# A change to a kernel

A Trainium2 kernel in raw Bass. Each change is traced through the code before it is run; then its result is given, and at the end why.

## The inputs

From the reference program:

~~~python
D_MODEL = 1024
BATCH = 1
SEQ = 512
DEPTH = 1
CHUNK = 64
D_MIX = D_MODEL
D_SSM = D_MIX // 2
D_ATT = D_MIX - D_SSM
SSM_GROUP = 16
N_SSM_GROUPS = D_SSM // SSM_GROUP
SSM_STATE = 64
HEAD_DIM = 64
N_HEADS = D_ATT // HEAD_DIM
LEFT_CHUNKS = 8
BAND = (LEFT_CHUNKS + 1) * CHUNK
MAX_REL = 128
D_FF = -(-8 * D_MODEL // (3 * 256)) * 256
D_IN = D_SSM + 3 * D_ATT
EPS = 1e-6
DT_MIN = 1e-3
DT_MAX = 1e-1
DEPTH_2 = 4
N_MIXERS = 3
SB_HEAD_DIM = 128
SB_HEADS = D_MODEL // SB_HEAD_DIM
DIFF_HALF_DIM = 128
DIFF_HEADS = D_MODEL // (2 * DIFF_HALF_DIM)
MEM_HEAD_DIM = 64
MEM_HEADS = 4
MEM_LEN = 256
MEM_WIDTH = MEM_HEADS * MEM_HEAD_DIM
MIX_WIDTH = D_MODEL
IN_WIDTH = 3 * MIX_WIDTH + MEM_WIDTH
OUT_IN_WIDTH = MIX_WIDTH + MEM_WIDTH
CONV_WIDTH = 3
D_FF_2 = -(-8 * D_MODEL // (3 * 256)) * 256
BLOCK_Q = 128
N_DIFF = (DEPTH_2 + 1) // 3
N_CONV = DEPTH_2 // 3
NORM_EPS = 1e-6
HEAD_NORM_EPS = 1e-5
LAMBDA_STD = 0.1
_drawn_inputs = setup_inputs
def setup_inputs(seed=0):
    out = dict(first_inputs(seed))
    for name, value in second_inputs(seed + 1).items():
        if name != "x":
            out[name + "_2"] = value
    return out
def setup_inputs(seed=0):
    import zlib
    import numpy as np
    out = dict(_drawn_inputs(seed))
    spreads = {}
    factors = {'ssm_lam_re': 8.0,
     'ssm_b_glu': 6.737,
     'lam_k1_2': 8.0,
     'g_diff_head_2': 4.678,
     'g_mem_2': 8.0,
     'g_final_2': 2.741}
    for name, (base, spread) in spreads.items():
        noise = np.random.default_rng([zlib.crc32(name.encode()), seed]).standard_normal(out[name].shape)
        drawn = base * np.exp(spread * noise) if base else spread * noise
        out[name] = __import__('jax').numpy.asarray(drawn.astype(out[name].dtype))
    for name, factor in factors.items():
        out[name] = (out[name] * factor).astype(out[name].dtype)
    return out
~~~

## The kernel

This version passes the check below. Parts that the changes do not touch are left out, as marked.

~~~python
import math
from contextlib import ExitStack
import concourse.bass as bass
from concourse import mybir
F32 = mybir.dt.float32
F32R = mybir.dt.float32r
ALU = mybir.AluOpType
ACT = mybir.ActivationFunctionType
AX = mybir.AxisListType
P = 128
T = 512
TT = T // P
D = 1024
KD = D // P
FF = 2816
KF = FF // P
DS = 512
GRP, HG, NS = 32, 16, 64
# ... lines 19 to 21 left out
NL = 4
NH2, DH2 = 8, 128
MEM, MH, MD = 256, 4, 64
WIN2 = 3 * D + MH * MD
KO = (D + MH * MD) // P
BANK = 512
UNIT = 2048
NEG, BIG = -1e30, 3e38
EPS, HEPS = 1e-6, 1e-5
U_IN1, U_GLU, U_OUT1 = 0, 8, 9
U_GU1 = U_OUT1 + 4
# ... lines 33 to 39 stand in the diff
ZQ = {0: 0, 2: 128, 3: 512, 1: 1024}
ZW = 1280
def wk(j):
    return T - P * j
def wq(i):
# ... lines 45 to 47 left out
C_CONV = 126
# ... lines 49 to 60 left out
def loop(eng, n, body, peel=1):
    for i in range(peel):
        body(i)
    if n > peel:
        with eng.Fori(peel, n) as i:
            body(i)
def build(nc, A, out, ext_dram):
    with ExitStack() as ctx:
        sems = {}
        def S(name):
            if name not in sems:
                sems[name] = ctx.enter_context(nc.semaphore(name))
            return sems[name]
        top = [1152]
        def at(name, offset, shape, dt=F32):
            return nc.alloc_sbuf_tensor_at(name, shape, dt, offset=offset)
        def place(nbytes):
            o = top[0]
            top[0] += (nbytes + 31) // 32 * 32
            return o
        x = at("x", place(KD * T * 4), [P, KD, T])
        H0 = place(2 * KD * T * 4)
        hh = at("hh", H0, [P, KD, T], F32R)
        hl = at("hl", H0 + KD * T * 4, [P, KD, T], F32R)
        A0 = place(KF * 2 * T * 4)
        act2 = at("act2", A0, [P, KF, 2, T], F32R)
        raw = at("raw", place(2 * UNIT * 4), [P, 2, UNIT])
        whi = at("whi", place(2 * UNIT * 4), [P, 2, UNIT], F32R)
        wlo = at("wlo", place(2 * UNIT * 4), [P, 2, UNIT], F32R)
        KV0 = place(2 * NL * 2 * MEM * 4)
        km = at("km", KV0, [P, NL, 2, MEM])
        vm = at("vm", KV0 + NL * 2 * MEM * 4, [P, NL, 2, MEM])
        GS0 = place(2 * T * 4)
        gs = at("gs", GS0, [P, 2, T])
        mq = at("mq", GS0, [P, 2, T])
        US0 = place(2 * T * 4)
# ... lines 97 to 103 stand in the diff
        negones = at("negones", place(P * 4), [P, P], F32R)
        mask = at("mask", place(P * 4), [P, P])
        cap = at("cap", place(P * 4), [P, P])
        cols = at("cols", place(152 * 4), [P, 152])
        rstdc = at("rstdc", place(TT * 4), [P, TT])
        sd = at("sd", place(TT * 4), [P, TT])
        epsc = at("epsc", place(4), [P, 1])
        hepsc = at("hepsc", place(4), [P, 1])
        mx = at("mx", place(32), [P, 2, 4])
        ngm = at("ngm", place(2 * 16), [P, 2, 4])
        sums = at("sums", place(2 * 16), [P, 2, 4])
        rec = at("rec", place(2 * 16), [P, 2, 4])
# ... lines 116 to 132 left out
        q2 = at("q2", QKV2, [P, 8, T])
        k2 = at("k2", QKV2 + 16384, [P, 8, T])
        v2 = at("v2", QKV2 + 32768, [P, TT, D])
        vf = at("vf", QKV2 + 32768, [P, 8, T])
# ... lines 137 to 140 left out
        ps = ctx.enter_context(nc.psum_tensor("ps", [P, 8 * BANK], F32))
        def bank(b, w=BANK, off=0):
            return ps[:, b * BANK + off:b * BANK + off + w]
        def col(c, n=1):
            return cols[:, c:c + n]
# ... lines 146 to 151 left out
        w_in2 = [A["w_in_2"][l].rearrange("(k p) n -> p k n", p=P) for l in range(NL)]
# ... lines 153 to 157 left out
        hi_made, lo_made, unit_used = S("hi_made"), S("lo_made"), S("unit_used")
        acc_free = S("acc_free")
# ... lines 160 to 163 left out
        mix_hi, mix_ready = S("mix_hi"), S("mix_ready")
        const_step, const_ready = S("const_step"), S("const_ready")
        G_GU1, G_KV, G_L0 = 8, 30, 38
        def g_in(l):
            return G_L0 + 35 * l
        def g_gu(l):
# ... lines 170 to 175 stand in the diff
        rows_a = at("rows_a", KV0 + 8192, [P, P])
        rows_b = at("rows_b", KV0 + 8192 + 512, [P, P])
        rows_s = at("rows_s", KV0 + 8192 + 1024, [P, 3, P])
        craw = at("craw", KV0 + 8192 + 2560, [P, 2, 4, 2, NS])
        ext = at("ext", H0 + 32768 - 2560, [P, 640])
        ldt = at("ldt", KV0 + 8192 + 6656, [P, 2])
        bt = at("bt", GS0, [P, 4, 2, P])
        ct = at("ct", US0, [P, ST, 2, 32])
        pbuf = [at(f"pbuf{i}", H0 + 5120 * i, [P, ZW]) for i in range(2)]
# ... lines 185 to 193 left out
        gl = at("gl", H0 + 8192, [P, 4, T], F32R)
        sig = at("sig", H0 + 16384, [P, 4, T])
        ze = at("ze", H0, [P, ZW])
        zu = at("zu", H0 + 5120, [P, ZW])
        uh = [at(f"uh{i}", H0 + 10240 + 10240 * i, [P, ZW], F32R) for i in range(2)]
        ul = [at(f"ul{i}", H0 + 15360 + 10240 * i, [P, ZW], F32R) for i in range(2)]
        az = [at(f"az{i}", H0 + 10240 + 10240 * i, [P, ZW]) for i in range(2)]
        osq = [at(f"osq{i}", H0 + 20480 + 2048 * i, [P, T]) for i in range(2)]
        dbias = at("dbias", H0 + 24576, [P, T])
# ... lines 203 to 212 stand in the diff
        def bcl(ap2, n):
            m = ap2.shape[1]
            return ap2.rearrange("p (m a) -> p m a", a=1).broadcast_to([P, m, n])
        n_small = [0]
        LAMBDA_INIT = 0.8 - 0.6 * math.exp(-0.3)
        block = ctx.enter_context(nc.Block())
        @block.sync
        def _(sp):
            sp.dma_start(xtok[:, :, :], A["x"][0].rearrange("(t p) d -> p t d", p=P)).then_inc(S("x_loaded"), 16)
            def load(slot, kn, cn, src, need):
                dst = raw[:, slot, 0:kn * cn].rearrange("p (k n) -> p k n", n=cn)
                if need is not None:
                    sp.wait_ge(lo_made, need)
                sp.dma_start(dst, src).then_inc(loaded[slot], 16)
            def pair_loop(n, u0, kn, cn, src_of, peel=0, per=2):
                def turn(i):
                    where, need = [], []
                    for j in range(per):
                        w, k0, kk, c0, step = src_of(j)
                        where.append((w, k0, kk, c0 + step * i if isinstance(i, int) else sp.snap(i * step + c0)))
                        u = u0 + j
                        if isinstance(i, int):
                            v = u + per * i - 1
                            need.append(v if v > 0 else None)
                        else:
                            need.append(sp.snap(i * per + (u - 1)))
                    for j in range(per):
                        w, k0, kk, off = where[j]
                        load((u0 + j) % 2, kk, cn, w[:, k0:k0 + kk, bass.ds(off, cn)], need[j])
                loop(sp, n, turn, peel)
# ... lines 243 to 248 left out
            load(U_GLU % 2, 4, 512, w_glu[:, 0:4, :], U_GLU - 1)
            pair_loop(2, U_OUT1, KD, 256, lambda j: (w_out1, 0, KD, 256 * j, 512))
            def memory():
                sp.wait_ge(S("mix_ready"), 8)
                sp.dma_start(mtok[:, :, :], A["mem_2"][0].rearrange("(t p) d -> p t d", p=P)).then_inc(S("mem_loaded"), 16)
            swiglu(U_GU1, w_g1, 0, w_u1, 0, w_d1, memory)
            for l in range(NL):
                for j in range(2):
                    u = U_KV + 2 * l + j
# ... lines 258 to 265 stand in the diff
                sp.wait_ge(S("out_tile"), 2 * (t + 1))
                sp.dma_start(out[P * t:P * t + P, :], otok[:, t, :]).then_inc(S("stored"), 16)
            sp.wait_ge(S("stored"), 16 * TT)
        @block.gpsimd
        def _(pool):
            g = nc.gpsimd
            g.memset(ident[:, :], 0.0).then_inc(const_step, 1)
# ... lines 273 to 297 left out
            for t in range(ST + 1):
                if t < ST:
# ... lines 300 to 302 left out
                    g.tensor_tensor(sx[0][:, :], sm[0][:, :], sm[1][:, :], ALU.add).then_inc(S("ssm_x"), 1)
# ... lines 304 to 315 left out
        def _(act):
# ... lines 317 to 349 left out
            def ahead(u0, i=0, per=0, j=0):
                v = u0 + j + 2
                if isinstance(i, int):
                    v += per * i
                    if v < UNITS:
                        high(v % 2, 16 * (v // 2 + 1), v - 1)
                else:
                    high(v % 2, i * (8 * per) + 16 * (v // 2 + 1), i * per + (v - 1))
            def residual(r, tiles=range(KD)):
                for t in tiles:
                    n = KD * r + t
                    act.wait_ge(x_new, n + 1)
                    if has_h(r):
                        a.activation(hh[:, t, :], x[:, t, :], ACT.Identity,
                                     scale=col(gain_col(r) + t)).then_inc(h_hi, 1)
# ... lines 365 to 403 left out
            def hankel(h):
                src = bass.AP(tensor=ext_dram.tensor, offset=640 * h, ap=[[1, P], [1, T]])
# ... lines 406 to 417 left out
            for t in range(NH1 + 1):
                if t < NH1:
# ... lines 420 to 423 left out
                    for i in range(4):
                        z = pbuf[t % 2][:, ZQ[i]:ZQ[i] + wq(i)]
                        a.activation(z, z, ACT.Exp, bias=ngm[:, t % 2, i:i + 1],
                                     accum_out=sums[:, t % 2, i:i + 1]).then_inc(S("a1_exp"), 1)
# ... lines 428 to 438 left out
            for c in range(4):
                if c < 3:
                    act.wait_ge(S("glu_done"), c + 1)
                else:
                    act.wait_ge(unit_used, U_GLU + 1)
                a.activation(sig[:, c, :], bank(c), ACT.Sigmoid, bias=col(C_BGLU + c)).then_inc(S("sig"), 1)
            def half_norm(n, src):
                for c in range(4):
# ... lines 447 to 453 left out
                    a.activation(sqb[:, m % 2, :], src[:, c, :], ACT.Square).then_inc(S("hn_sq"), 1)
                act.wait_ge(S("hn_ssum"), n + 1)
                a.activation(rstd[:, :], bank(6), ACT.Sqrt, bias=epsc[:, :], scale=1.0 / DS).then_inc(S("hn_sd"), 1)
                for c in range(4):
                    m = 4 * n + c
                    act.wait_ge(S("hn_y"), m + 1)
                    slot = (4 if n == 0 else 0) + c
                    a.activation(act2[:, slot, 0, :], src[:, c, :], ACT.Copy).then_inc(mix_hi, 1)
# ... lines 462 to 466 left out
            def memory_norm():
                act.wait_ge(S("mem_loaded"), 16)
                for t in range(2):
                    a.activation(gs[:, :, :].rearrange("p a n -> p (a n)"), mtok[:, t, :], ACT.Square,
                                 accum_out=sums[:, 0, t:t + 1]).then_inc(S("mem_sq"), 1)
                    act.wait_ge(S("mem_sq"), t + 1)
                a.activation(rec[:, 0, 0:2], sums[:, 0, 0:2], ACT.Sqrt, bias=epsc[:, :], scale=1.0 / D).then_inc(S("mem_sd"), 1)
            swiglu(0, U_GU1, G_GU1, 1, memory_norm)
            for k in range(KD):
                act.wait_ge(S("mem_tr"), k + 1)
                a.activation(mh[:, k, :], bank(k, MEM), ACT.Identity, scale=col(C_MEM + k)).then_inc(S("mem_hi"), 1)
            norm(2)
# ... lines 479 to 499 stand in the diff
                    z = ps[:, 3 * BANK * (t % 2):3 * BANK * (t % 2) + ZW]
                    if t < NH2:
                        act.wait_ge(S("k_z"), n + 1)
                        if t:
# ... lines 504 to 506 left out
                        a.activation(ze[:, :], ze[:, :], ACT.Exp, scale=-1.0).then_inc(S("k_e"), 1)
                        act.wait_ge(S("k_e"), 3 * n + 2)
                        a.activation(ze[:, :], ze[:, :], ACT.Ln, bias=1.0).then_inc(S("k_e"), 1)
                    if 1 <= t <= NH2:
                        act.wait_ge(S("k_cap"), 2 * n)
                        a.activation(az[(t - 1) % 2][:, :], ps[:, 3 * BANK * ((t - 1) % 2):3 * BANK * ((t - 1) % 2) + ZW], ACT.Exp).then_inc(S("k_a"), 1)
                    if t < NH2:
# ... lines 514 to 516 left out
                        a.activation(uh[t % 2][:, :], zu[:, :], ACT.Copy).then_inc(S("k_uh"), 1)
                    if t >= 2:
                        act.wait_ge(S("k_o"), n - 1)
                        a.activation(act2[:, t - 2, 0, :], bank(6 + t % 2), ACT.Copy).then_inc(mix_hi, 1)
            def differential():
                act.wait_ge(S("d_lamsum"), 1)
                a.activation(lam[:, 2:4], bank(3, 2), ACT.Exp).then_inc(S("d_lamexp"), 1)
                for hd in range(4):
                    for c in range(2):
                        m = 2 * hd + c
                        act.wait_ge(S("d_ngm"), m + 1)
                        for i in range(4):
                            z = pbuf[c][:, ZQ[i]:ZQ[i] + wq(i)]
                            a.activation(z, z, ACT.Exp, bias=ngm[:, c, i:i + 1],
                                         accum_out=sums[:, c, i:i + 1]).then_inc(S("d_exp"), 1)
                    act.wait_ge(S("d_tr"), hd + 1)
                    a.activation(ptb[0][:, :], ps[:, 3 * BANK:3 * BANK + ZW], ACT.Copy).then_inc(S("d_pt"), 1)
                    act.wait_ge(S("d_pv"), hd + 1)
                    for d in range(2):
                        a.activation(osq[d][:, :], bank(6 + d), ACT.Square).then_inc(S("d_sq"), 1)
                    act.wait_ge(S("d_ssum"), hd + 1)
                    a.activation(ors[:, :], bank(3), ACT.Sqrt, bias=hepsc[:, :], scale=1.0 / 256).then_inc(S("d_sd"), 1)
# ... lines 539 to 566 stand in the diff
                    residual(4 + 2 * l, (2 * p, 2 * p + 1))
                swiglu(1 + l, u0 + L_GU, g_gu(l), 4 + 2 * l)
            norm(11)
            for t in range(TT):
                for d in range(2):
                    n = 2 * t + d
                    act.wait_ge(S("out_tr"), n + 1)
                    a.activation(otok[:, t, 512 * d:512 * d + 512], bank(n % 4), ACT.Copy).then_inc(S("out_tile"), 1)
        @block.vector
        def _(dve):
            v = nc.vector
            chain = [0]
            def link(ins):
                chain[0] += 1
                ins.then_inc(S("vec_chain"), 1)
                dve.wait_ge(S("vec_chain"), chain[0])
            def residual(r, wait, src, mode):
                def finish(t):
                    if has_h(r):
                        hn = KD * h_index(r) + t
                        dve.wait_ge(h_hi, hn + 1)
                        if r == 0 and t == 6:
                            dve.wait_ge(S("ext_stored"), 16)
                        v.scalar_tensor_tensor(out=hl[:, t, :], in0=x[:, t, :], scalar=col(gain_col(r) + t),
                                               in1=hh[:, t, :].bitcast(F32), op0=ALU.mult,
                                               op1=ALU.subtract).then_inc(h_ready, 1)
                def add_square(t):
                    n = KD * r + t
                    dve.wait_ge(sq_ready, n + 1)
                    if t == 0:
                        v.tensor_copy(sqacc[:, :], sqb[:, n % 2, :]).then_inc(sq_summed, 1)
                    else:
                        dve.wait_ge(sq_summed, n)
                        v.tensor_tensor(sqacc[:, :], sqacc[:, :], sqb[:, n % 2, :], ALU.add).then_inc(sq_summed, 1)
# ... lines 601 to 625 left out
            def swiglu(s, u0, gc, r):
                def turn(i):
# ... lines 628 to 643 left out
                    at_ = 2 * i if isinstance(i, int) else i * 2
# ... lines 645 to 703 left out
            for r in range(2):
                for c in range(4):
                    src = ps[:, (2 + r) * BANK + P * c:(2 + r) * BANK + P * c + P].rearrange("p (j g h) -> p j g h", j=4, g=2)
                    for gi in range(2):
                        rows = slice(NS * gi, NS * gi + NS)
# ... lines 709 to 738 left out
            def out_pair(g, dst, scale=1.0):
                src = ps[:, 2 * BANK * (g % 2):2 * BANK * (g % 2) + 2 * BANK].rearrange("p (a n) -> p a n", a=2)
                v.scalar_tensor_tensor(out=dst, in0=src, scalar=scale, in1=bc(rstd[:, :], 2),
                                       op0=ALU.mult, op1=ALU.mult).then_inc(acc_free, 1)
            def out_tokens(par, dst):
                src = ps[:, 2 * BANK * par:2 * BANK * par + 2 * BANK].rearrange("p (t n) -> p t n", t=TT)
                v.tensor_tensor(dst, src, bcl(rstdc[:, :], 256), ALU.mult).then_inc(acc_free, 1)
            def input_matrix():
# ... lines 747 to 764 left out
                for r in range(2):
                    link(v.tensor_tensor(t1, braw[:, r, :, :], bcl(pr(12), HG), ALU.mult))
                    link(v.tensor_tensor(t2, braw[:, 1 - r, :, :], bcl(pr(13), HG), ALU.mult))
                    for gi in range(2):
                        rows = slice(NS * gi, NS * gi + NS)
# ... lines 770 to 848 left out
            def half_norm(n, src, g, slot0):
                for c in range(4):
                    m = 4 * n + c
                    if n == 1:
                        dve.wait_ge(S("sig"), c + 1)
                        v.tensor_tensor(src[:, c, :], src[:, c, :], sig[:, c, :], ALU.mult).then_inc(S("y_gated"), 1)
                    dve.wait_ge(S("hn_sq"), m + 1)
                    if c == 0:
                        v.tensor_copy(sqacc[:, :], sqb[:, m % 2, :]).then_inc(S("hn_sum"), 1)
                    else:
                        dve.wait_ge(S("hn_sum"), m)
                        v.tensor_tensor(sqacc[:, :], sqacc[:, :], sqb[:, m % 2, :], ALU.add).then_inc(S("hn_sum"), 1)
# ... lines 861 to 865 left out
                for c in range(4):
                    m = 4 * n + c
                    dve.wait_ge(mix_hi, m + 1)
                    v.tensor_tensor(act2[:, slot0 + c, 1, :], src[:, c, :], act2[:, slot0 + c, 0, :].bitcast(F32),
                                    ALU.subtract).then_inc(mix_ready, 1)
            half_norm(0, ya, C_ATT, 4)
            half_norm(1, yu, C_SSM, 0)
            residual(1, lambda t: dve.wait_ge(unit_used, U_OUT1 + t // 2 + 1) if t % 2 else dve.wait_ge(resid_done, t // 2 + 1), lambda t: bank((4 + t) % 8), "add")
# ... lines 874 to 876 left out
            for t in range(2):
                v.tensor_scalar(mtok[:, t, :], mtok[:, t, :], rec[:, 1, t:t + 1], None, ALU.mult).then_inc(S("mem_scaled"), 1)
            residual(2, lambda t: down_tile(U_DN1, 4, t), lambda t: bank(t), "add")
# ... lines 880 to 886 left out
            def kv_turn(i):
                for j in range(2):
                    dve.wait_ge(unit_used, U_KV + 2 * i + j + 1 if isinstance(i, int) else i * 2 + (U_KV + j + 1))
                    src = ps[:, 2 * BANK * j:2 * BANK * j + 2 * BANK].rearrange("p (a n) -> p a n", a=2)[:, :, 0:MEM]
                    dst = (km, vm)[j][:, bass.ds(i, 1), :, :].rearrange("p o a n -> p (o a) n")
                    v.tensor_scalar(dst, src, 1.0, None, ALU.mult).then_inc(acc_free, 1)
            loop(dve, NL, kv_turn, peel=0)
# ... lines 894 to 916 stand in the diff
                    if 1 <= t <= NH2:
                        z = ps[:, 3 * BANK * ((t - 1) % 2):3 * BANK * ((t - 1) % 2) + 3 * BANK]
                        dve.wait_ge(S("k_cum"), n)
                        z3 = z.rearrange("p (b n) -> p b n", b=3)[:, :, 0:P]
                        v.tensor_tensor(z3, z3, bc(cap[:, :], 3), ALU.min).then_inc(S("k_cap"), 1)
                        v.tensor_tensor(z[:, ZK[3]:ZK[3] + P], z[:, ZK[3]:ZK[3] + P], cap[:, :], ALU.min).then_inc(S("k_cap"), 1)
                    if t < NH2:
                        z = ps[:, 3 * BANK * (t % 2):3 * BANK * (t % 2) + ZW]
# ... lines 925 to 927 left out
                        v.scalar_tensor_tensor(out=zu[:, :], in0=z, scalar=0.0, in1=ze[:, :], op0=ALU.max,
                                               op1=ALU.add).then_inc(S("k_u"), 1)
# ... lines 930 to 938 left out
            def differential(m0):
                for c in range(2):
                    v.tensor_tensor(lam[:, c:c + 1], col(C_LAM + 2 * c), col(C_LAM + 2 * c + 1), ALU.mult).then_inc(S("d_lam"), 1)
# ... lines 942 to 950 left out
                for hd in range(4):
# ... lines 952 to 954 left out
                    for c in range(2):
                        m = 2 * hd + c
                        dve.wait_ge(S("d_z"), m + 1)
                        for i in range(4):
                            v.tensor_tensor(pbuf[c][:, ZQ[i]:ZQ[i] + wq(i)], ps[:, ZQ[i]:ZQ[i] + wq(i)],
                                            dbias[:, T - wq(i):T], ALU.add).then_inc(S("d_s"), 1)
                        for i in range(4):
                            dve.wait_ge(S("d_s"), 4 * m + i + 1)
                            v.tensor_reduce(mx[:, c, i:i + 1], pbuf[c][:, ZQ[i]:ZQ[i] + wq(i)], AX.X, ALU.max).then_inc(S("d_mx"), 1)
                        dve.wait_ge(S("d_mx"), 4 * (m + 1))
                        v.tensor_scalar(ngm[:, c, :], mx[:, c, :], -1.0, None, ALU.mult).then_inc(S("d_ngm"), 1)
# ... lines 966 to 969 left out
                    for i in range(4):
                        z = pbuf[0][:, ZQ[i]:ZQ[i] + wq(i)]
                        v.tensor_scalar(z, z, rec[:, 0, i:i + 1], None, ALU.mult).then_inc(S("d_p"), 1)
                    for i in range(4):
                        z = slice(ZQ[i], ZQ[i] + wq(i))
                        dve.wait_ge(S("d_p"), 8 * hd + i + 1)
                        v.scalar_tensor_tensor(out=pbuf[0][:, z], in0=pbuf[1][:, z], scalar=rec[:, 1, i:i + 1],
                                               in1=pbuf[0][:, z], op0=ALU.mult, op1=ALU.add).then_inc(S("d_p"), 1)
                        if i == 3:
                            dve.wait_ge(S("d_p"), 8 * hd + 8)
                    dve.wait_ge(S("d_sd"), hd + 1)
                    link(v.reciprocal(ors[:, :], ors[:, :]))
                    for d in range(2):
                        v.scalar_tensor_tensor(out=us[:, d, :], in0=bank(6 + d), scalar=gdiff[:, d:d + 1], in1=ors[:, :],
# ... lines 984 to 1032 stand in the diff
                residual(r + 1, lambda t: down_tile(u0 + L_DN, 10 * (l + 1) + 4, t), lambda t: bank(t), "add")
            norm(11)
            dve.wait_ge(rstd_ready, 36)
            for t in range(KD):
                v.scalar_tensor_tensor(out=x[:, t, :], in0=x[:, t, :], scalar=col(C_FIN2 + t), in1=rstd[:, :],
                                       op0=ALU.mult, op1=ALU.mult).then_inc(S("out_scaled"), 1)
        @block.tensor
        def _(pe):
            mm, tr = nc.tensor.matmul, nc.tensor.transpose
# ... lines 1042 to 1045 left out
            def unit_ready(u, i=0, per=0):
                pe.wait_ge(lo_made, u + 1 + per * i if isinstance(i, int) else i * per + (u + 1))
            def feature_tiles(slot, banks, xh, xl, kn=KD, n=2, k0=0, first=True, last=True, gate=None, outer_k=True, ks=None):
                ends = {}
                ks = range(kn) if ks is None else ks
                order = [(k, c) for k in ks for c in range(n)] if outer_k else [(k, c) for c in range(n) for k in ks]
                for k, c in order:
                    if gate is not None and c == 0:
                        gate(k)
                    w = slice(k * P * n + P * c, k * P * n + P * c + P)
                    ends[c] = three(banks(c), whi[:, slot, w], wlo[:, slot, w], xh(k0 + k), xl(k0 + k),
                                    first and k == 0, last and k == kn - 1)
                return ends
            def token_tiles(slot, par, th, tl, n=TT, step=256):
                for t in range(n):
                    dst = ps[:, 2 * BANK * par + step * t:2 * BANK * par + step * t + 256]
                    for k in range(KD):
                        hs, ls = th[:, k, P * t:P * t + P], tl[:, k, P * t:P * t + P]
                        w = slice(256 * k, 256 * k + 256)
                        mm(dst, hs, whi[:, slot, w], start=k == 0, stop=False, skip_group_check=True)
                        mm(dst, ls, whi[:, slot, w], start=False, stop=False, skip_group_check=True)
                        e = mm(dst, hs, wlo[:, slot, w], start=False, stop=k == KD - 1, skip_group_check=True)
                return e
            XH, XL = (lambda k: hh[:, k, :]), (lambda k: hl[:, k, :])
            AH, AL = (lambda k: act2[:, k, 0, :]), (lambda k: act2[:, k, 1, :])
            def norm_sum(r, b=6):
                pe.wait_ge(sq_summed, KD * (r + 1))
# ... lines 1073 to 1128 left out
            for t in range(NH1 + 2):
                if t < NH1:
                    h, f, rows = t, t // 2, slice(64 * (t % 2), 64 * (t % 2) + 64)
# ... lines 1132 to 1151 left out
                if t >= 2:
                    h = t - 2
                    f, r0 = h // 2, 64 * (h % 2)
# ... lines 1155 to 1161 left out
            def y_out(i):
                pe.wait_ge(S("ssm_y"), 2 * i + 2)
                c, j = i // 4, i % 4
                dst = ps[32 * j:32 * j + 32, (4 + c) * BANK:(5 + c) * BANK]
# ... lines 1166 to 1168 left out
            for i in range(ST + 2):
                if i < ST:
                    c, rows = i // 4, slice(32 * (i % 4), 32 * (i % 4) + 32)
# ... lines 1172 to 1197 left out
            def swiglu(s, u0, gc, r):
                first_turn(r, u0, 4, 0)
                with pe.Fori(1, FF // 256) as i:
                    for j in range(2):
                        unit_ready(u0 + j, i, 2)
                        pe.wait_ge(acc_free, i * 2 + (gc + j - 1))
                        feature_tiles((u0 + j) % 2, lambda c: bank(4 + 2 * j + c), XH, XL)[1].then_inc(unit_used, 1)
                def down(i):
                    for j in range(6):
                        slot = (u0 + 22 + j) % 2
# ... lines 1208 to 1216 left out
                        ends[3].then_inc(unit_used, 1)
# ... lines 1218 to 1221 left out
            for k in range(KD):
                pe.wait_ge(x_new, 2 * KD + k + 1)
# ... lines 1224 to 1226 left out
            pe.wait_ge(S("mem_ready"), KD)
            norm_sum(2)
            norm_row(2)
            def kv(i):
                for j in range(2):
                    unit_ready(U_KV + j, i, 2)
                    if not (isinstance(i, int) and i == 0):
                        pe.wait_ge(acc_free, G_KV + 2 * i + j - 1 if isinstance(i, int) else i * 2 + (G_KV + j - 1))
                    slot = (U_KV + j) % 2
                    if j == 0:
                        e = feature_tiles(slot, lambda c: bank(c, MEM), lambda k: mh[:, k, :], lambda k: ml[:, k, :])[1]
                    else:
                        e = token_tiles(slot, 1, mh, ml, n=2, step=BANK)
# ... lines 1240 to 1279 stand in the diff
                    if t < NH2:
                        base = 3 * BANK * (t % 2)
                        if t >= 2:
                            pe.wait_ge(S("k_a"), n - 1)
                        elif t == 0:
                            pe.wait_ge(mix_ready, m0 + 2)
                        for j in (0, 1, 3, 2):
                            e = mm(ps[:, base + ZK[j]:base + ZK[j] + wk(j)], k2[:, t, P * j:P * j + P], q2[:, t, P * j:T],
# ... lines 1288 to 1299 left out
                    if t >= 2:
                        h = t - 2
                        pe.wait_ge(S("k_a"), n - 1)
                        if h >= 2:
                            pe.wait_ge(mix_ready, m0 + 2 + h - 1)
# ... lines 1305 to 1308 left out
            def differential(m0):
                pe.wait_ge(S("d_lam"), 2)
                pe.wait_ge(mix_ready, m0 + 2)
                mm(bank(3, 2), ones[:, :], lam[:, 0:2], start=True, stop=True).then_inc(S("d_lamsum"), 1)
                pe.wait_ge(S("d_lamexp"), 1)
                for hd in range(4):
# ... lines 1315 to 1331 left out
                    for d in range(2):
                        for j in range(4):
                            e = mm(bank(6 + d, T - P * j, P * j), v2[:, j, 256 * hd + P * d:256 * hd + P * d + P],
                                   ptb[0][:, ZK[j]:ZK[j] + wk(j)], start=j == 0, stop=j == 3, skip_group_check=True)
                    e.then_inc(S("d_pv"), 1)
                    pe.wait_ge(S("d_sq"), 2 * hd + 2)
                    mm(bank(3), ones[:, :], osq[0][:, :], start=True, stop=False)
                    mm(bank(3), ones[:, :], osq[1][:, :], start=False, stop=True).then_inc(S("d_ssum"), 1)
                    pe.wait_ge(S("d_sd"), hd + 1)
# ... lines 1341 to 1371 stand in the diff
                        if j:
                            ends[0].then_inc(resid_done, 1)
                        ends[1].then_inc(unit_used, 1)
                for half in range(2):
                    loop(pe, 2, lambda i: out_proj(half, i), peel=0)
                swiglu(1 + l, u0 + L_GU, g_gu(l), 4 + 2 * l)
            norm_sum(11)
            norm_row(11)
            pe.wait_ge(S("out_scaled"), KD)
# ... lines 1381 to 1395 left out
def kernel(**inputs):
# ... lines 1397 to 1407 left out
    ext_dram = nc.dram_tensor("bias_rows", (NH1, 640), _mybir.dt.float32, kind="Internal").ap()
# ... lines 1409 to 1411 left out
~~~

## The check

Each version is built for the chip and then run in the instruction-level simulator with its race detector on. The run must end, and the outputs must be finite and agree with the reference within bounds. A version can fail by a data race, a semaphore race, a deadlock, NaN or inf, wrong values, a read of memory that it has not written, or a refusal by the build. The simulator fills memory that was never written with NaN and refuses most reads of bytes that still belong to an earlier tile.

## Change 1, to the kernel above

~~~diff
--- before.py
+++ after.py
@@ -33,7 +33,7 @@
 U_DN1 = U_GU1 + 2 * (FF // 256)
 U_KV = U_DN1 + 12
 U_L0 = U_KV + 2 * NL
-L_QK, L_V, L_MQ, L_O, L_GU, L_DN = 0, 8, 12, 13, 21, 43
+L_V, L_O, L_GU, L_DN = 9, 13, 21, 43
 PER_LAYER = 55
 UNITS = U_L0 + NL * PER_LAYER
 ZK = {0: 0, 1: 512, 3: 896, 2: 1024}
@@ -97,7 +97,8 @@
         us = at("us", US0, [P, 2, T])
         rstd = at("rstd", place(T * 4), [P, T])
         sqacc = at("sqacc", place(T * 4), [P, T])
-        sqb = at("sqb", place(2 * T * 4), [P, 2, T])
+        SQB0 = place(2 * T * 4)
+        sqb = at("sqb", SQB0, [P, 2, T])
         ident = at("ident", place(P * 4), [P, P])
         ones = at("ones", place(P * 4), [P, P])
         negtri = at("negtri", place(P * 4), [P, P], F32R)
@@ -170,6 +171,9 @@
             return g_in(l) + 13
         def u_layer(l):
             return U_L0 + PER_LAYER * l
+        def mix_index(l, slot):
+            order = (0, 1, 8, 2, 3, 9, 4, 5, 6, 7) if l == 2 else (8, 9, 0, 1, 2, 3, 4, 5, 6, 7)
+            return 8 + 10 * l + order.index(slot)
         braw = at("braw", QKV1 + 16384, [P, 2, ST, HG])
         bpre = at("bpre", QKV1 + 16384 + 2048, [P, 2, ST, 32])
         prep = at("prep", place(20 * ST * 4), [P, 20, ST])
@@ -203,10 +207,10 @@
         dist = at("dist", H0 + 26624, [P, T])
         dneg = at("dneg", H0 + 28672, [P, T])
         ors = at("ors", H0 + 30720, [P, T])
-        mp = [at(f"mp{i}", H0 + 4096 * i, [P, 4, MEM]) for i in range(2)]
-        mt = [at(f"mt{i}", H0 + 8192 + 4096 * i, [P, 2, T]) for i in range(2)]
-        cv = at("cv", H0, [P, T + 2])
-        cy = [at(f"cy{i}", H0 + 4096 + 2048 * i, [P, T]) for i in range(2)]
+        mp = at("mp", A0 + 4 * 2 * T * 4, [P, 4, MEM])
+        mt = at("mt", A0 + 5 * 2 * T * 4, [P, 2, T])
+        cv = at("cv", SQB0, [P, T + 2])
+        cy = [at(f"cy{i}", US0 + 2048 * i, [P, T]) for i in range(2)]
         def bc(ap2, n):
             m = ap2.shape[1]
             return ap2.rearrange("p (a m) -> p a m", a=1).broadcast_to([P, n, m])
@@ -258,8 +262,11 @@
                     load(u % 2, KD, 256, w_kv2[l][:, :, 256 * j:256 * j + 256], u - 1)
             for l in range(NL):
                 u0 = u_layer(l)
-                pair_loop(6, u0, KD, 256, lambda j: (w_in2[l], 0, KD, 256 * j, 512))
-                load((u0 + L_MQ) % 2, KD, 256, w_in2[l][:, :, 3 * D:3 * D + 256], u0 + L_MQ - 1)
+                load(u0 % 2, KD, 256, w_in2[l][:, :, 3 * D:3 * D + 256], u0 - 1)
+                if l == 2:
+                    pair_loop(2, u0 + 1, KD, 256, lambda j: (w_in2[l], 0, KD, D * (j % 3) + 256 * (j // 3), 512), per=6)
+                else:
+                    pair_loop(6, u0 + 1, KD, 256, lambda j: (w_in2[l], 0, KD, 256 * j, 512))
                 pair_loop(4, u0 + L_O, 5, 256, lambda j: (w_o2[l], 5 * j, 5, 0, 256))
                 swiglu(u0 + L_GU, w_f2[l], 0, w_f2[l], FF, w_d2[l])
             for t in range(TT):
@@ -479,21 +486,24 @@
             residual(3)
             for u in range(8):
                 ahead(U_KV + u)
-            def memory_attention(l):
-                for h in range(MH + 1):
-                    n = MH * l + h
-                    if h < MH:
-                        act.wait_ge(S("m_ngm"), n + 1)
-                        for i in range(4):
-                            a.activation(mp[h % 2][:, i, :], ps[:, MEM * i + 1024 * (h % 2):MEM * (i + 1) + 1024 * (h % 2)],
-                                         ACT.Exp, bias=ngm[:, h % 2, i:i + 1], scale=MD ** -0.5,
-                                         accum_out=sums[:, h % 2, i:i + 1]).then_inc(S("m_exp"), 1)
-                    if h:
-                        act.wait_ge(S("m_tr"), n)
-                        a.activation(mt[(h - 1) % 2][:, :, :], ps[:, 4 * BANK:6 * BANK].rearrange("p (a n) -> p a n", a=2), ACT.Copy).then_inc(S("m_pt"), 1)
-                for f in range(2):
+            def memory_step(l, n):
+                if n in (6, 10):
+                    f = (n - 6) // 4
                     act.wait_ge(S("m_pv"), MH * l + 2 * f + 2)
                     a.activation(act2[:, 8 + f, 0, :], bank(6 + f), ACT.Copy).then_inc(mix_hi, 1)
+                if n % 2 == 0 and 2 <= n <= 8:
+                    m = MH * l + (n - 2) // 2
+                    act.wait_ge(S("m_ngm"), m + 1)
+                    for i in range(4):
+                        a.activation(mp[:, i, :], ps[:, 4 * BANK + MEM * i:4 * BANK + MEM * (i + 1)],
+                                     ACT.Exp, bias=ngm[:, 0, i:i + 1], scale=MD ** -0.5,
+                                     accum_out=sums[:, 0, i:i + 1]).then_inc(S("m_exp"), 1)
+                if n % 2 and 3 <= n <= 9:
+                    m = MH * l + (n - 3) // 2
+                    act.wait_ge(S("m_tr"), m + 1)
+                    if m:
+                        act.wait_ge(S("m_pv"), m)
+                    a.activation(mt[:, :, :], ps[:, 4 * BANK:6 * BANK].rearrange("p (a n) -> p a n", a=2), ACT.Copy).then_inc(S("m_pt"), 1)
             def stick(idx):
                 for t in range(NH2 + 2):
                     n = NH2 * idx + t
@@ -539,28 +549,27 @@
                     for d in range(2):
                         act.wait_ge(S("d_on"), 2 * hd + d + 1)
                         a.activation(act2[:, 2 * hd + d, 0, :], us[:, d, :], ACT.Copy).then_inc(mix_hi, 1)
-            def conv():
-                for t in range(8):
-                    act.wait_ge(S("c_y"), t + 1)
-                    a.activation(act2[:, t, 0, :], cy[t % 2][:, :], ACT.Copy).then_inc(mix_hi, 1)
+            def conv_step(n):
+                if n in (4, 7, 10, 13):
+                    for t in (2 * ((n - 4) // 3), 2 * ((n - 4) // 3) + 1):
+                        act.wait_ge(S("c_y"), t + 1)
+                        a.activation(act2[:, t, 0, :], cy[t % 2][:, :], ACT.Copy).then_inc(mix_hi, 1)
             for l in range(NL):
                 u0 = u_layer(l)
                 norm(3 + 2 * l)
-                for j in range(2):
-                    ahead(u0, 0, 2, j)
-                if l in (0, 3):
-                    a.preload_act_table_set("natural_log_exp_and_others")
-                with act.Fori(1, 6) as i:
-                    for j in range(2):
-                        ahead(u0, i, 2, j)
-                ahead(u0 + L_MQ)
-                memory_attention(l)
+                for n in range(L_O):
+                    ahead(u0 + n)
+                    if n == 0 and l in (0, 3):
+                        a.preload_act_table_set("natural_log_exp_and_others")
+                    memory_step(l, n)
+                    if l == 2:
+                        conv_step(n)
                 if l in (0, 3):
                     stick(l // 3)
                 elif l == 1:
                     differential()
                 else:
-                    conv()
+                    conv_step(L_O)
                 for p in range(4):
                     for j in range(2):
                         ahead(u0 + L_O, p, 2, j)
@@ -894,23 +903,19 @@
             def mix_low(slot, src, n):
                 dve.wait_ge(mix_hi, n + 1)
                 v.tensor_tensor(act2[:, slot, 1, :], src, act2[:, slot, 0, :].bitcast(F32), ALU.subtract).then_inc(mix_ready, 1)
-            def memory_attention(l, m0):
-                def finish(h):
-                    n = MH * l + h
-                    dve.wait_ge(S("m_exp"), 4 * (n + 1))
-                    link(v.reciprocal(rec[:, h % 2, :], sums[:, h % 2, :]))
-                    v.tensor_tensor(mp[h % 2][:, :, :], mp[h % 2][:, :, :], bcl(rec[:, h % 2, :], MEM), ALU.mult).then_inc(S("m_p"), 1)
-                for h in range(MH + 1):
-                    n = MH * l + h
-                    if h < MH:
-                        dve.wait_ge(S("m_z"), n + 1)
-                        src = ps[:, 1024 * (h % 2):1024 * (h % 2) + 1024].rearrange("p (i n) -> p i n", i=4)
-                        link(v.tensor_reduce(mx[:, h % 2, :], src, AX.X, ALU.max))
-                        v.tensor_scalar(ngm[:, h % 2, :], mx[:, h % 2, :], -(MD ** -0.5), None, ALU.mult).then_inc(S("m_ngm"), 1)
-                    if h:
-                        finish(h - 1)
-                for f in range(2):
-                    mix_low(8 + f, bank(6 + f), m0 + f)
+            def memory_step(l, n):
+                if n in (6, 10):
+                    f = (n - 6) // 4
+                    mix_low(8 + f, bank(6 + f), mix_index(l, 8 + f))
+                if n % 2 == 0 and 2 <= n <= 8:
+                    m = MH * l + (n - 2) // 2
+                    dve.wait_ge(S("m_z"), m + 1)
+                    src = ps[:, 4 * BANK:6 * BANK].rearrange("p (i n) -> p i n", i=4)
+                    link(v.tensor_reduce(mx[:, 0, :], src, AX.X, ALU.max))
+                    v.tensor_scalar(ngm[:, 0, :], mx[:, 0, :], -(MD ** -0.5), None, ALU.mult).then_inc(S("m_ngm"), 1)
+                    dve.wait_ge(S("m_exp"), 4 * (m + 1))
+                    link(v.reciprocal(rec[:, 0, :], sums[:, 0, :]))
+                    v.tensor_tensor(mp[:, :, :], mp[:, :, :], bcl(rec[:, 0, :], MEM), ALU.mult).then_inc(S("m_p"), 1)
             def stick(idx, m0):
                 for t in range(NH2 + 2):
                     n = NH2 * idx + t
@@ -984,49 +989,51 @@
                                                op0=ALU.mult, op1=ALU.mult).then_inc(S("d_on"), 1)
                     for d in range(2):
                         mix_low(2 * hd + d, us[:, d, :], m0 + 2 + 2 * hd + d)
-            def conv(m0):
-                link(v.memset(cv[:, 0:2], 0.0))
-                for t in range(8):
-                    link(v.tensor_tensor(cv[:, 2:T + 2], k2[:, t, :], vf[:, t, :], ALU.mult))
-                    y = cy[t % 2][:, :]
-                    if t >= 2:
-                        dve.wait_ge(mix_hi, m0 + 2 + t - 1)
-                    link(v.tensor_scalar(y, cv[:, 2:T + 2], col(C_CONV + 16 + t), None, ALU.mult))
-                    link(v.scalar_tensor_tensor(out=y, in0=cv[:, 1:T + 1], scalar=col(C_CONV + 8 + t), in1=y,
-                                                op0=ALU.mult, op1=ALU.add))
-                    link(v.scalar_tensor_tensor(out=y, in0=cv[:, 0:T], scalar=col(C_CONV + t), in1=y,
-                                                op0=ALU.mult, op1=ALU.add))
-                    v.tensor_tensor(y, y, q2[:, t, :], ALU.mult).then_inc(S("c_y"), 1)
-                    mix_low(t, y, m0 + 2 + t)
+            def conv_step(n):
+                if n in (4, 7, 10, 13):
+                    for t in (2 * ((n - 4) // 3), 2 * ((n - 4) // 3) + 1):
+                        mix_low(t, cy[t % 2][:, :], mix_index(2, t))
+                if n in (3, 6, 9, 12):
+                    dve.wait_ge(acc_free, g_in(2) + n + 1)
+                    for t in (2 * (n // 3) - 2, 2 * (n // 3) - 1):
+                        if t:
+                            dve.wait_ge(S("c_y"), t)
+                        if t >= 2:
+                            dve.wait_ge(mix_ready, mix_index(2, t - 2) + 1)
+                        else:
+                            link(v.memset(cv[:, 0:2], 0.0))
+                        link(v.tensor_tensor(cv[:, 2:T + 2], k2[:, t, :], vf[:, t, :], ALU.mult))
+                        y = cy[t % 2][:, :]
+                        link(v.tensor_scalar(y, cv[:, 2:T + 2], col(C_CONV + 16 + t), None, ALU.mult))
+                        link(v.scalar_tensor_tensor(out=y, in0=cv[:, 1:T + 1], scalar=col(C_CONV + 8 + t), in1=y,
+                                                    op0=ALU.mult, op1=ALU.add))
+                        link(v.scalar_tensor_tensor(out=y, in0=cv[:, 0:T], scalar=col(C_CONV + t), in1=y,
+                                                    op0=ALU.mult, op1=ALU.add))
+                        v.tensor_tensor(y, y, q2[:, t, :], ALU.mult).then_inc(S("c_y"), 1)
             for l in range(NL):
                 u0 = u_layer(l)
                 norm(3 + 2 * l)
                 dve.wait_ge(rstd_ready, 3 * (4 + 2 * l))
                 scale = 1.0 if l == 2 else DH2 ** -0.5
-                def qk_turn(i, dst, g, sc):
-                    for j in range(2):
-                        dve.wait_ge(unit_used, g + 2 * i + j + 1 if isinstance(i, int) else i * 2 + (g + j + 1))
-                        at_ = 4 * i + 2 * j if isinstance(i, int) else i * 4 + 2 * j
-                        out_pair(j, dst[:, bass.ds(at_, 2), :], sc)
-                loop(dve, 2, lambda i: qk_turn(i, q2, u0, scale), peel=0)
-                loop(dve, 2, lambda i: qk_turn(i, k2, u0 + 4, 1.0), peel=0)
-                if l == 2:
-                    loop(dve, 2, lambda i: qk_turn(i, vf, u0 + L_V, 1.0), peel=0)
-                else:
-                    with dve.Fori(0, 2) as i:
-                        for j in range(2):
-                            dve.wait_ge(unit_used, i * 2 + (u0 + L_V + j + 1))
-                            out_tokens(j, v2[:, :, bass.ds(i * 512 + 256 * j, 256)])
-                dve.wait_ge(unit_used, u0 + L_O)
-                out_pair(0, mq[:, :, :])
                 m0 = 8 + 10 * l
-                memory_attention(l, m0)
+                for n in range(L_O):
+                    dve.wait_ge(unit_used, u0 + n + 1)
+                    stream, p = divmod(n - 1, 4) if l != 2 else ((n - 1) % 3, (n - 1) // 3)
+                    if n == 0:
+                        out_pair(0, mq[:, :, :])
+                    elif stream == 2 and l != 2:
+                        out_tokens(n % 2, v2[:, :, 256 * p:256 * p + 256])
+                    else:
+                        out_pair(n % 2, (q2, k2, vf)[stream][:, 2 * p:2 * p + 2, :], 1.0 if stream else scale)
+                    memory_step(l, n)
+                    if l == 2:
+                        conv_step(n)
                 if l in (0, 3):
                     stick(l // 3, m0)
                 elif l == 1:
                     differential(m0)
                 else:
-                    conv(m0)
+                    conv_step(L_O)
                 r = 4 + 2 * l
                 residual(r, lambda t: dve.wait_ge(unit_used, u0 + L_O + 2 * (t // 2) + 2) if t % 2 else dve.wait_ge(resid_done, 10 * (l + 1) + t // 2 + 1), lambda t: bank((4 + t) % 8), "add")
                 swiglu(1 + l, u0 + L_GU, g_gu(l), r)
@@ -1240,40 +1247,30 @@
                     e.then_inc(unit_used, 1)
             loop(pe, NL, kv, peel=1)
             pe.wait_ge(acc_free, G_L0)
-            def memory_attention(l):
-                def z(h):
-                    n, f, rows = MH * l + h, h // 2, slice(64 * (h % 2), 64 * (h % 2) + 64)
-                    if h >= 2:
-                        pe.wait_ge(S("m_exp"), 4 * (n - 1))
+            def memory_step(l, n):
+                if n % 2 == 0 and 4 <= n <= 10:
+                    h = (n - 4) // 2
+                    f, r0 = h // 2, 64 * (h % 2)
+                    pe.wait_ge(S("m_pt"), MH * l + h + 1)
+                    for j in range(2):
+                        e = mm(ps[r0:r0 + 64, (6 + f) * BANK:(7 + f) * BANK], vm[:, l, j, MD * h:MD * h + MD],
+                               mt[:, j, :], start=j == 0, stop=j == 1, skip_group_check=True)
+                    e.then_inc(S("m_pv"), 1)
+                if n % 2 == 0 and 2 <= n <= 8:
+                    h = (n - 2) // 2
+                    f, rows = h // 2, slice(64 * (h % 2), 64 * (h % 2) + 64)
                     for i in range(4):
-                        o = 1024 * (h % 2) + MEM * i
+                        o = 4 * BANK + MEM * i
                         e = mm(ps[:, o:o + MEM], mq[rows, f, P * i:P * i + P], km[rows, l, f, :], start=i % 2 == 0,
                                stop=True, skip_group_check=True)
                     e.then_inc(S("m_z"), 1)
-                def t_(h):
-                    n = MH * l + h
-                    pe.wait_ge(S("m_p"), n + 1)
-                    if h:
-                        pe.wait_ge(S("m_pt"), n)
+                if n % 2 and 3 <= n <= 9:
+                    h = (n - 3) // 2
+                    pe.wait_ge(S("m_p"), MH * l + h + 1)
                     for j in range(2):
                         for i in range(4):
-                            e = tr(bank(4 + j, P, P * i), mp[h % 2][:, i, P * j:P * j + P], ident[:, :])
+                            e = tr(bank(4 + j, P, P * i), mp[:, i, P * j:P * j + P], ident[:, :])
                     e.then_inc(S("m_tr"), 1)
-                def pv(h):
-                    n, f, r0 = MH * l + h, h // 2, 64 * (h % 2)
-                    pe.wait_ge(S("m_pt"), n + 1)
-                    for j in range(2):
-                        e = mm(ps[r0:r0 + 64, (6 + f) * BANK:(7 + f) * BANK], vm[:, l, j, MD * h:MD * h + MD],
-                               mt[h % 2][:, j, :], start=j == 0, stop=j == 1, skip_group_check=True)
-                    e.then_inc(S("m_pv"), 1)
-                pe.wait_ge(acc_free, g_in(l) + 13)
-                for h in range(MH + 2):
-                    if h < MH:
-                        z(h)
-                    if 1 <= h <= MH:
-                        t_(h - 1)
-                    if h >= 2:
-                        pv(h - 2)
             def stick(l, idx, m0):
                 for t in range(NH2 + 2):
                     n = NH2 * idx + t
@@ -1341,31 +1338,27 @@
             for l in range(NL):
                 u0, g0, m0, r = u_layer(l), g_in(l), 8 + 10 * l, 3 + 2 * l
                 first_turn(r, u0, 0, 6)
-                with pe.Fori(1, 6 if l == 2 else 4) as i:
-                    for j in range(2):
-                        unit_ready(u0 + j, i, 2)
-                        pe.wait_ge(acc_free, i * 2 + (g0 + j - 1))
-                        feature_tiles((u0 + j) % 2, lambda c: bank(2 * j + c), XH, XL)[1].then_inc(unit_used, 1)
+                for n in range(2, L_O):
+                    unit_ready(u0 + n)
+                    pe.wait_ge(acc_free, g0 + n - 1)
+                    if l != 2 and n >= L_V:
+                        e = token_tiles((u0 + n) % 2, n % 2, hh, hl)
+                    else:
+                        e = feature_tiles((u0 + n) % 2, lambda c: bank(2 * (n % 2) + c), XH, XL)[1]
+                    e.then_inc(unit_used, 1)
+                    memory_step(l, n)
                 if l != 2:
-                    with pe.Fori(0, 2) as i:
-                        for j in range(2):
-                            unit_ready(u0 + L_V + j, i, 2)
-                            pe.wait_ge(acc_free, i * 2 + (g0 + 8 + j - 1))
-                            e = token_tiles((u0 + L_V + j) % 2, j, hh, hl)
-                            e.then_inc(unit_used, 1)
-                unit_ready(u0 + L_MQ)
-                pe.wait_ge(acc_free, g0 + 11)
-                e = feature_tiles((u0 + L_MQ) % 2, lambda c: bank(c), XH, XL)[1]
-                e.then_inc(unit_used, 1)
-                memory_attention(l)
+                    pe.wait_ge(acc_free, g0 + L_O)
                 if l in (0, 3):
                     stick(l, l // 3, m0)
                 elif l == 1:
                     differential(m0)
-                pe.wait_ge(mix_ready, m0 + 10)
+                pe.wait_ge(mix_ready, mix_index(l, 4) + 1)
                 def out_proj(half, i):
                     base = 2048 * (1 - half)
                     for j in range(2):
+                        if half == 0 and j == 1:
+                            pe.wait_ge(mix_ready, m0 + 10)
                         unit_ready(u0 + L_O + 4 * half + j, i, 2)
                         ends = feature_tiles((u0 + L_O + j) % 2, lambda c: ps[:, bass.ds(1024 * i + (base + 512 * c) if isinstance(i, int) else i * 1024 + (base + 512 * c), 512)],
                                              AH, AL, kn=5, k0=5 * j, first=j == 0, last=j == 1, outer_k=False)
~~~

### Trace

1. Hunks in diff order.
- Constants: `L_V` becomes 9; `L_QK` and `L_MQ` go. Unit 0 of a layer is now mq.
- `SQB0` names the offset of `sqb`.
- `mix_index` is new; it maps an act2 slot to its `mix_hi`/`mix_ready` count.
- `mp` and `mt` become single buffers at act2 slots 4 and 5; `cv` moves onto `sqb`, `cy` onto `us`.
- SP loads mq first, then q,k,v; for l==2 they are interleaved with `per=6`.
- ACT gets `memory_step` (banks 4-7, `m_*` semaphores) and `conv_step`, inside an unrolled unit loop.
- DVE gets the same two steps and the unit loop with `out_pair`/`out_tokens`.
- PE gets `memory_step` with scores in banks 4-5, the unit loop, and split `mix_ready` waits.

2. Load order against consumer order. For l==2, turn i, j=0..5 loads column `1024*(j%3)+256*(j//3)+512*i`. Unit n=1+6i+j; DVE uses stream (n-1)%3 and p=(n-1)//3=2i+j//3, so column 1024*stream+256p. For n=4: j=3, column 256, stream 0, p=1. For n=12: i=1, j=5, column 2048+256+512=2816, stream 2, p=3. These match. `need` is `i*per+(u-1)` and the slot parity holds because 6 is even. For other layers, n=9..12 give stream 2, matching `n >= L_V`. PE writes banks `2*(n%2)+c` and DVE reads `n%2`; `first_turn(r,u0,0,6)` covers n=0,1, and its body is left out.

3. Banks 4-5, head 0. At n=2 PE waits `acc_free >= g0+1`, which is DVE's `out_pair(0, mq)`, so `mq` is complete before the score matmuls. `start=i % 2 == 0` opens each bank once. DVE waits `m_z`, reduces, and increments `m_ngm`. ACT waits `m_ngm` and reads PSUM into `mp`. DVE waits `m_exp >= 4(m+1)`, scales `mp`, and increments `m_p`. At n=3 PE waits `m_p` before transposing over banks 4-5, so both readers are finished. ACT waits `m_tr`, copies to `mt`, and increments `m_pt`. At n=4 PE waits `m_pt >= 4l+1` for pv(0) before issuing scores(1), which covers the overwrite of banks 4-5. Each link has its wait, and the same chain holds through head 3 at n=8,9,10.

4. Single `mp`, `mt`, `mx`, `ngm`, `sums`, `rec`. Can Exp(h+1) overwrite `mp` while the transposes of h read it? The chain is `m_tr`, ACT copy, `m_pt`, PE wait, `m_z`, `m_ngm`, then ACT, so the write is ordered. The `mt` overwrite waits `m_pv >= m`. `ngm` and `sums` are reused only after `m_z(m+1)`, which follows `m_p(m)`. Banks 6-7: pv writes bank 6 at n=4 and 6, and bank 7 at n=8 and 10. ACT reads bank 6 after `m_pv >= 4l+2`. DVE reads it after `mix_hi`, so the two engines are not on the bank together.

5. act2 aliasing. A slot is 2*T*4=4096 bytes, so `mp` is slot 4 and `mt` is slot 5. The last `mt` read is pv(3) at n=10. For l==2, ACT writes slots 4,5 in `conv_step(10)` after `memory_step(10)` waited `m_pv >= 4l+4`. DVE's low halves wait `mix_hi` behind that. For the other layers, slots 4,5 are written later still, after the same wait. The previous layer's down-projection read act2 before `residual` and `norm`, which precede the new unit loop.

6. `mix_index` for l==2. ACT order is n=4: 0,1; n=6: 8; n=7: 2,3; n=10: 9,4,5; n=13: 6,7. This equals the tuple, and DVE issues in the same order. PE waits `mix_index(2,4)+1 = 28+6+1 = 35` before reading slots 0-4; the first seven entries include 0,1,2,3,4. For l=0 the wait is 8+6+1=15, covering 8,9,0..4. `m0+10` precedes j==1 (`k0=5`). On i=1 both waits are already met.

7. out_proj half 0 starts at base 2048, so i=0 writes banks 4,5 and i=1 writes banks 6,7. In `stick`, banks `6+t%2` hold heads up to 7, which `mix_low` reads. i=1, j=0 comes after the `m0+10` wait of i=0, j=1, so those reads are done. Do banks 4,5 still serve `stick` at count m0+7? Slot 4 is head 4's output, but PE has already issued all of `stick`. Odd t uses banks 3-5 (ZW=1280 from bank 3). Head 7's z is read by ACT's `az[...]` Exp, and PE at t=9 waits `k_a >= n-1`, which is head 7's Exp. That closes it. In `differential`, banks 3-5 are read by the `ptb` copy; the pv waits are left out, and bank 3 is closed by `pe.wait_ge(S("d_sd"), hd + 1)`.

8. Do hh/hl aliases at H0 collide with the unit loop? `ze`, `pbuf` and `dbias` overlay hh/hl, which PE reads through unit 12. ACT's `stick` waits `k_z`, which PE issues after unit 12 and `acc_free >= g0+13`. DVE's `differential` starts after `unit_used >= u0+13`. `mp`, `mt`, `cv` and `cy` have left H0.

9. Conv on DVE. At n=3 it waits `acc_free >= g_in(2)+4`, its own `out_pair` for vf[0:2], which follows those for q2 and k2. `cv` needs 514*4=2056 of `sqb`'s 4096 bytes. `sqb` was last written by ACT before `sq_ready` and read by DVE before `sq_summed`, both ahead of `rstd_ready`, which DVE waits for. The memset runs for t=0 and t=1. t=1 waits `c_y >= 1`, and every `cv` read is linked. For `cy` reuse, t=2 at n=6 waits `mix_ready >= 29`, its own `mix_low(0)` from n=4, which followed ACT's read. t=7 at n=12 waits 36, which is slot 5 at index 35, issued at n=10. The later `sqb` writes in `residual` follow `x_new`, which DVE issues after out_proj, and out_proj follows `mix_ready`. `us` is next used by swiglu, also later.

10. Deadlock check. ACT at step n runs `ahead(u0+n)` for unit n+2, then blocks on `m_ngm`, which needs PE step n. PE step n needs `lo_made` for unit n, produced two steps earlier. The body of `high` and the producer of `lo_made` are left out; its need argument is `v-1`, that is unit n consumed. PE's n+1 unit needs `acc_free >= g0+n`, DVE step n-1, and its `m_p` wait needs DVE step n, which needs ACT step n. ACT `conv_step(4)` needs `c_y` from DVE n=3, and DVE n=4 needs ACT's `mix_hi` at n=4, after ACT's Exp at n=4, which needs only DVE's earlier `m_ngm`. At n=6 DVE's `mix_low(8)` needs the ACT copy, which needs pv(1) at PE n=6. That pv needs ACT's `m_pt` at n=5. No cycle appears.

11. Removed waits. `acc_free >= g_in+13` is kept for l != 2; for l==2, `mix_ready >= 35` and DVE order cover banks 4,5, and `m0+10` comes after n=12 for banks 0-3. Bank 6 held the output of `norm_row`; pv(0) at n=4 follows `acc_free`, which follows `rstd_ready`. `mq` shares bytes with `gs`, and its write now comes right after the norm, behind swiglu's down-projection.

12. No fault was followed to a failure. The riskiest new access is the write of act2 slots 4,5 over `mp`/`mt` at n=10, closed by `act.wait_ge(S("m_pv"), MH * l + 2 * f + 2)`. The remaining risk lies in unprinted lines: `first_turn`'s use of banks, `norm_row`, and instruction growth from unrolling. The forecast is a pass.

Verdict before the run: it passes the check (chance of passing: 70 in 100).

### Result

The version passed the check.

## Why change 1 passed

A near version failed with a data race:

~~~text
RaceCondition: Single-core race (core 0)
READ(vf_96) without proper synchronization with prior op WRITE(vf_96) which is DVE instruction #1385, but this READ is only synchronized with DVE instructions through #1383.
Prior Instruction I-5255 : DVE TensorScalarPtr wait:S[unit_used]>=175 out=[dt.float32@vf_96_set+2048:[[4096, 128], [1, 1024]]] in=[dt.float32@ps_set+1024:[[4096, 128], [1, 1024]], 1, dt.float32@rstd_61_set:[[512, 128], [0, 2], [1, 512]]] op0=AluOpType.mult reverse0=False op1=AluOpType.mult reverse1=False apply_transpose=False is_tensor_scalar_addr=False is_scalar_tensor_tensor=True is_tensor_tensor_scan=False negate_second_output=False  update:S[acc_free]++1
[cut]
~~~

From that version to this one:

~~~diff
--- before.py
+++ after.py
@@ -995,4 +995,5 @@
                         mix_low(t, cy[t % 2][:, :], mix_index(2, t))
                 if n in (3, 6, 9, 12):
+                    dve.wait_ge(acc_free, g_in(2) + n + 1)
                     for t in (2 * (n // 3) - 2, 2 * (n // 3) - 1):
                         if t:
~~~

The tightest spot is DVE's `conv_step`, which reads q2, k2 and vf right behind the `out_pair` that writes vf on the same engine. For l==2, steps n=3, 6, 9, 12 have stream (n-1)%3=2, so `out_pair` writes vf[:, 2p:2p+2, :], and `k2[:, t, :], vf[:, t, :]` is read within that same step. The Trainium skill, "VectorE: DVE Perf Modes", states that a read-after-write between Vector instructions is not made safe by queue order and the drain; the message applies that rule.

The protecting line is `dve.wait_ge(acc_free, g_in(2) + n + 1)`. `out_pair` increments `acc_free` once per unit, so that count is reached when unit n's write completes.

The near version lacks this line and failed with READ(vf_96) unsynchronized with WRITE(vf_96). The writer I-5255 updates `acc_free` and writes vf at +2048 = 4*512 elements, length 1024: vf[:, 4:6, :], p=2, n=9. The reader is cut off; it is likely the product for t=4. There `c_y >= 4` and `mix_ready >= 32` name only instructions of n=6 and n=7. At n=3 the linked memset follows the write, which likely explains why nothing was reported there. Behaviour on the chip: not run.

The trace in hindsight. Step 9 decided it by citing the `acc_free >= g_in(2)+4` wait, but only for n=3; the near run shows the wait is needed at n=9. Step 12 named slots 4,5 as riskiest rather than this vf read.

Resting on left-out lines: step 2 (`first_turn`), step 5 (down-projection reads of act2), step 7 (the pv waits of `differential`), step 9 (`norm`, the ACT writes of `sqb`), step 10 (`high`, the producer of `lo_made`). The pass settles, for the simulator, the doubts on `first_turn`, `norm_row` and instruction growth from unrolling.

To carry over. When a consumer is interleaved into a producer's loop on the same Vector queue in raw Bass, check for every trip, not only the first, that some wait covers the completion count of the write just issued, since waits that name older instructions do not cover it.
